# A change to a kernel

A Trainium2 kernel in Tile. Each change is traced through the code before it is run; then its result is given, and at the end why.

## The inputs

From the reference program:

~~~python
D_MODEL = 1024
BATCH = 1
SEQ = 512
DEPTH = 2
M_HEADS = 4
M_HEAD_DIM = 128
M_WIDTH = M_HEADS * M_HEAD_DIM
M_CONV = 4
M_CHUNK = 128
M_INIT = -1e30
ROPE_DIM = 64
ROPE_THETA = 10000.0
S_HEADS = 8
S_HEAD_DIM = ROPE_DIM
S_WIDTH = S_HEADS * S_HEAD_DIM
S_KV_RANK = 256
IDX_HEADS = 4
IDX_DIM = ROPE_DIM
IDX_TOPK_MAX = 256
S_QBLOCK = 64
DA_HEADS = 4
DA_HEAD_DIM = ROPE_DIM
DA_V_DIM = 2 * DA_HEAD_DIM
DA_WIDTH = DA_HEADS * DA_V_DIM
DA_QBLOCK = 128
N_BRANCH = 3
BRANCH_WIDTH = 512
FF_DIM = ((8 * D_MODEL + 3 * 256 - 1) // (3 * 256)) * 256
EPS = 1e-6
_SEG_SIZES = (
    2 * M_WIDTH,
    M_WIDTH,
    M_WIDTH,
    2 * M_HEADS,
    S_WIDTH,
    S_KV_RANK,
    IDX_HEADS * IDX_DIM,
    IDX_DIM,
    IDX_HEADS,
    2 * DA_HEADS * DA_HEAD_DIM,
    2 * DA_HEADS * DA_HEAD_DIM,
    DA_WIDTH,
    N_BRANCH * D_MODEL,
)
IN_COLS = sum(_SEG_SIZES)
EXPAND = 2
D_INNER = EXPAND * D_MODEL
NEG = -1e30
A_WIDTH = D_INNER // 2
POOL_SIZES = (2, 4, 8, 16)
B_GROUPS = 4
def setup_inputs(seed=0):
    out = dict(first_inputs(seed))
    for name, value in second_inputs(seed + 1).items():
        if name != "x":
            out[name + "_2"] = value
    return out
def setup_inputs(seed=0):
    import zlib
    import numpy as np
    out = dict(_drawn_inputs(seed))
    spreads = {}
    factors = {'b_gate': 6.873,
     'mlstm_conv_b': 3.14,
     'mlstm_norm_g': 5.177,
     'dsa_kv_norm_g': 8.0,
     'dsa_q_norm_g': 8.0,
     'dsa_k_norm_g': 8.0,
     'diff_q_norm_g': 4.37,
     'diff_k_norm_g': 4.245,
     'diff_lambda': 4.205,
     'diff_out_norm_g': 3.55,
     'even_norm_2': 7.877,
     'even_pool_scale_2': 8.0,
     'even_bs_2': 8.0,
     'odd_norm_2': 8.0}
    for name, (base, spread) in spreads.items():
        noise = np.random.default_rng([zlib.crc32(name.encode()), seed]).standard_normal(out[name].shape)
        drawn = base * np.exp(spread * noise) if base else spread * noise
        out[name] = __import__('jax').numpy.asarray(drawn.astype(out[name].dtype))
    for name, factor in factors.items():
        out[name] = (out[name] * factor).astype(out[name].dtype)
    return out
~~~

## The kernel

This version passes the check below. Parts that the changes do not touch are left out, as marked.

~~~python
import math
from contextlib import ExitStack
import concourse.bass as bass
import concourse.tile as tile
from concourse import mybir
from concourse._compat import with_exitstack
from concourse.masks import make_identity
FT = mybir.dt.float32
FR = mybir.dt.float32r
AF = mybir.ActivationFunctionType
OP = mybir.AluOpType
AX = mybir.AxisListType
P = 128
D = 1024
T = 512
NT = T // P
KD = D // P
# ... lines 18 to 32 left out
FREE = "free"
SPREAD = ("ld", "mc", "y", "md", "mk", "pad")
W_BUFS = 4
# ... lines 36 to 40 left out
LIMIT = 1200.0
# ... lines 42 to 63 left out
        self.done = self.free = False
# ... lines 65 to 73 left out
        self.done = v is self
# ... lines 75 to 83 left out
        self.at = self.net.now
# ... lines 85 to 90 left out
class Net:
    def __init__(self, ctx, tc, ins, out, dumps=None):
        self.tc, self.nc, self.ins, self.out = tc, Core(self, tc.nc), ins, out
# ... lines 94 to 98 left out
        self.tp = pool("tp")
        self.pp = pool("pp", space=bass.MemoryType.PSUM)
# ... lines 101 to 108 left out
        self.slots = {tag: [0.0] * n for tag, n in {**BUFS, **CAPS}.items()}
    def tile(self, pool, shape, tag, bufs, dt=FT):
        self.n += 1
        return pool.tile(list(shape), dt, name=f"{tag}_{self.n}", tag=tag, bufs=bufs)
    def buf(self, tag, shape=(P, T), dt=FT):
        return self.tile(self.tp, shape, tag, BUFS[tag], dt)
    def s4(self, shape=(P, 2, T), dt=FT):
        return self.buf("s4", shape, dt)
    def tmp(self, shape=(P, T)):
        return self.buf("tmp", shape)
# ... lines 119 to 122 left out
    def one(self, name, shape):
        return self.tile(self.tp, shape, name, 1)
    def ps(self, tag, shape=(P, T)):
        return self.tile(self.pp, shape, tag, {"g": 4, "s": 2, "t": 2}[tag])
    def scratch(self):
        return self.tile(self.dp, (NT, P, T), "scr", 48)
    def chunks(self, n):
        out = Chunks()
        for a in range(0, n, 2):
            w = min(2, n - a)
            hi, lo = self.s4((P, w, T), FR), self.s4((P, w, T), FR)
            out.pairs.append((hi, lo))
            out += [(hi[:, j, :], lo[:, j, :]) for j in range(w)]
        return out
# ... lines 137 to 167 left out
    def spawn(self, gen, rank=0, limit=LIMIT):
        s = Stream(self, gen, limit)
        s.rank = rank
        self.streams.append(s)
        self.streams.sort(key=lambda s: s.rank)
        return s
    def evac(self, gen):
        s = Stream(self, gen, 1e9)
        s.ready += LAG
        self.evacs.append(s)
        return s
    def run(self, gens, width):
        gens, live = list(gens), []
        while gens or live:
            live = [s for s in live if not s.done]
            if gens and len(live) < width:
                live.append(Stream(self, gens.pop(0)))
            for s in live:
                s.advance()
            yield
# ... lines 188 to 200 left out
    def wait(self, *handles):
        for h in handles:
            while not h.over():
                self.idle()
    @staticmethod
    def until(*handles):
        while not all(h.over() for h in handles):
            yield
# ... lines 209 to 213 left out
    def take(self, **need):
        while not all(self.can(tag, n) for tag, n in need.items()):
            yield
        for tag, n in need.items():
            self.grab(tag, n)
    def step(self, **need):
        yield
        yield from self.take(**need)
    def give(self, tag, n=1, store=False):
        at = (self.cur.ready if self.cur else self.now) + (LOAD if store else 0.0)
        self.slots[tag] += [at] * n
# ... lines 225 to 228 left out
    def store(self, dst, src):
        s = self.cur
        ready = s.ready
        self.nc.sync.dma_start(dst, src)
        s.stored = s.ready
        s.ready = ready
    def want(self, key, w, r0, nk, c0, n, parts=None):
        step = max(1, 1024 // n)
        first = len(self.units)
        for k in range(0, nk, step):
            kn = min(step, nk - k)
            rows = w[r0 + k * P:r0 + (k + kn) * P, :]
            at, srcs = 0, []
            for c, width in parts or [(c0, n)]:
                srcs.append((at, width, rows[:, c:c + width].rearrange("(k p) n -> p k n", p=P)))
                at += width
            self.units.append([srcs, kn, n, None, 0.0, None])
        self.segs.append((key, first, len(self.units)))
    def want_panel(self, key, w, cols, q):
        first, tiles = len(self.units), {}
        nk = 1024 // q
        for loaded, summed, used, freed in (
                ("11", None, "11", ()), ("12", "12", "11", ()), ("22", "22", "11", ()), (None, None, "22", ()),
                (None, "22", "12", ("22", "12")), ("21", None, "21", ()), (None, "21", "11", ("21", "11"))):
            for h in range(4 // nk):
                src = None
                if loaded:
                    r, c = (loaded[0] == "2") * T + h * nk * P, cols[loaded[1] == "2"]
                    src = w[r:r + nk * P, c:c + q].rearrange("(k p) n -> p k n", p=P)
                of = lambda b: (b, h) if b else None
                self.units.append([[(0, q, src)], nk, q, None, 0.0,
                                   dict(tiles=tiles, load=of(loaded), add=of(summed), use=(used, h),
                                        free=[(b, h) for b in freed], added=False)])
        self.segs.append((key, first, len(self.units)))
# ... lines 263 to 270 left out
    def load_unit(self):
        u = self.units[self.loaded]
        if u[5]:
            b = u[5]["load"]
            if b:
                tag = self.raw_tag(b)
                self.grab(tag)
                S = (P, u[1], u[2])
                raw = self.s4(S) if tag == "sr" else self.tile(self.wp, S, "wraw", RAW_AHEAD)
                self.nc.sync.dma_start(raw, u[0][0][2])
                u[5]["tiles"][b] = (raw, self.arrive)
# ... lines 282 to 286 left out
        for at, width, src in u[0]:
# ... lines 288 to 290 left out
    def split_unit(self):
# ... lines 292 to 294 left out
        hi = self.tile(self.wp, (P, u[1], u[2]), "whi", W_BUFS, FR)
        lo = self.tile(self.wp, (P, u[1], u[2]), "wlo", W_BUFS, FR)
# ... lines 297 to 299 left out
            raw = u[5]["tiles"][u[5]["use"]][0]
# ... lines 301 to 305 left out
        same = ahead and u[5] and nxt[5]["use"] == u[5]["use"]
# ... lines 307 to 323 left out
            t = sp["tiles"][sp["use"]][0]
            self.nc.vector.tensor_add(t, t, sp["tiles"][sp["add"]][0])
# ... lines 326 to 335 left out
    def gemm(self, key, x, evac, side, order="split", before=None, ready=None):
# ... lines 337 to 342 left out
        at = [(u, j) for u in range(u0, u1) for j in range(self.units[u][1])]
# ... lines 344 to 349 left out
        elif order == "pair":
            steps = [(o, k, full) for k in ks for o in os[:2]] + [(o, k, full) for o in os[2:] for k in ks]
        elif order == "whole":
            steps = [(o, k, full) for o in os for k in ks]
        else:
            cut = next((k for k in ks if at[k][0] >= u0 + 2), nk)
            steps = [(o, k, full) for part in (ks[:cut], ks[cut:]) for o in os for k in part]
        last_of_unit = {at[k][0]: q for q, (o, k, t) in enumerate(steps)}
        last_of_out = {o: q for q, (o, k, t) in enumerate(steps)}
        ps, handles, begun = {}, {}, set()
        for q, (o, k, t) in enumerate(steps):
            u, j = at[k]
            if before:
                self.wait(*(before[o:o + 1] if side == "A" else before[t.start // P:t.stop // P]))
            if o not in ps:
                while len(self.outs) + len(ps) - len(handles) >= 4:
                    h = self.outs.pop(0)
# ... lines 367 to 371 left out
            if ready:
                self.wait(ready[k])
            wh, wl = self.units[u][3][j]
            xh, xl = x[k]
            s = slice(o * P, min((o + 1) * P, n) if side == "B" else (o + 1) * P)
# ... lines 377 to 382 left out
                nc.tensor.matmul(out, a, b, start=(k == 0 and p == 0), stop=(k == nk - 1 and p == 2))
            if last_of_unit[u] == q:
                self.used = u + 1
                self.slots["w"].append(self.now + LAG)
            if last_of_out[o] == q:
                handles[o] = self.evac(evac(o, ps[o]))
                self.outs.append(handles[o])
            self.advance()
        return [handles[o] for o in os]
    def x_blocks(self, out, spread=0):
# ... lines 393 to 418 stand in the diff
            nc.vector.tensor_sub(f, block(self.xh, i, k, k0), block(self.xh, 2, 1, k0))
            yield
# ... lines 421 to 428 stand in the diff
            nc.vector.scalar_tensor_tensor(f, f, -1.0, block(self.xh, 1, k, k0), op0=OP.mult, op1=OP.subtract)
            yield
            nc.vector.tensor_sub(f, f, block(self.xl, 1, k, k0))
            yield
        def part(k0):
            f = yield from difference(2, 2, k0)
            yield from keep("s1", f, k0)
            yield from negated_less(f, 1, k0)
# ... lines 437 to 454 stand in the diff
            if tag != "mc":
                self.give(tag, BUFS[tag])
    def panel(self, key, sx, store):
        nc = self.nc
        name, u0, u1 = self.segs[self.seg_at]
        assert name == key
        self.seg_at += 1
        q = T // 2
        def operand(what, k, t):
            ts = slice(t * P, (t + 1) * P)
            if what in sx:
                return [a[:, ts] for a in sx[what][k]]
            i, kk = int(what[1]) - 1, int(what[2]) - 1
            return [a[:, kk * 4 + k, i * q + t * P:i * q + (t + 1) * P] for a in (self.xh, self.xl)]
        def bank():
            while len(self.outs) + sum(h is None for h in live) >= 4:
                h = self.outs.pop(0)
# ... lines 472 to 475 left out
        live = []
# ... lines 477 to 479 left out
        def keep(what, ps):
            def gen(t):
                yield from self.take(tmp=1)
                kept[what, t] = self.tmp()
                nc.scalar.copy(kept[what, t], ps[t])
                yield FREE
            return gen
        def close(what, ps, half, i):
            def gen(t):
                y = kept[what, t]
                if what == "p1":
                    nc.vector.tensor_add(y, y, ps[t])
                    self.give("S")
                else:
                    nc.vector.scalar_tensor_tensor(y, y, -1.0, ps[t], op0=OP.mult, op1=OP.subtract)
                yield FREE
                store(half, i + t, y)
            return gen
        def last(t):
            yield from self.take(tmp=1)
            y = self.tmp()
            nc.scalar.copy(y, a[t])
            yield FREE
            store(0, 2 + t, y)
        pending = {}
        for what, ps, begins, ev in (("a11", a, True, keep("p1", a)), ("s1", b, True, keep("p5", b)),
                                     ("s2", a, False, keep("r2", a)), ("s4", b, False, close("r2", b, 1, 0)),
                                     ("s3", a, False, close("p5", a, 1, 2)), ("a12", c, True, close("p1", c, 0, 0)),
                                     ("a22", a, False, last)):
            if begins:
                if ps is c:
                    self.hold("S", 2)
# ... lines 512 to 518 left out
            hs = []
# ... lines 520 to 545 left out
    def panel_b(self, key, sx, after):
# ... lines 547 to 551 left out
        live, pending = [], {}
# ... lines 553 to 566 left out
        of = lambda ps, t: ps[:, t * q:(t + 1) * q]
# ... lines 568 to 591 left out
        done = {}
# ... lines 593 to 637 left out
    def split(self, hi, lo, src):
        self.nc.scalar.activation(hi, src, AF.Copy)
        self.nc.vector.tensor_sub(lo, src, hi.bitcast(FT))
# ... lines 641 to 656 left out
    def columns(self, src2d, rows, dst):
        nc = self.nc
        yield from self.take(tmp=1)
        t = self.tmp((P, P))
        nc.sync.dma_start(t[:rows, :], src2d)
        yield from self.step(t=1)
        tr = self.ps("t")
        nc.tensor.transpose(tr[:, :rows], t[:rows, :], self.ident[:rows, :rows])
        nc.vector.tensor_copy(dst, tr[:, :rows])
        self.give("t")
        self.give("tmp")
        yield
# ... lines 669 to 673 left out
    def ld(self, src, shape=(P, NT, P)):
        t = self.buf("ld", shape)
        self.nc.sync.dma_start(t, src)
        return t
    def silu2(self, dst, ps):
        self.nc.scalar.activation(dst, ps, AF.Tanh, scale=0.5)
        yield
        self.nc.vector.scalar_tensor_tensor(dst, dst, 1.0, ps, op0=OP.add, op1=OP.mult)
        yield FREE
    def setup(self):
        nc, ins = self.nc, self.ins
# ... lines 685 to 713 left out
        self.xT = [(self.xh[:, k, :], self.xl[:, k, :]) for k in range(KD)]
# ... lines 715 to 738 left out
        yield from self.take(tmp=2)
# ... lines 740 to 774 left out
        yield from self.take(tmp=2)
# ... lines 776 to 795 left out
    def rope(self, out3, z3, c2, s2, h, t2):
        nc = self.nc
        s4 = s2.rearrange("p (o t d) -> p o t d", o=1, t=2).to_broadcast([P, h, 2, 32])
# ... lines 799 to 804 left out
        yield from self.take(tmp=2)
# ... lines 806 to 819 left out
    def pair_load(self, scr, pair, tag="ld"):
# ... lines 821 to 824 left out
        yield from self.take(t=1)
# ... lines 826 to 832 left out
        yield from self.take(ld=3, y=1, qk=2)
# ... lines 834 to 854 left out
        ps = self.ps("s"), self.ps("s")
# ... lines 856 to 869 left out
    def transpose_probs(self, p, w):
        yield from self.take(t=1)
        tr = self.transposed([p[:, j * P:(j + 1) * P] for j in range(w // P)])
        self.give("s")
        pt = self.buf("pt")
# ... lines 875 to 878 left out
        yield from self.take(tmp=1)
# ... lines 880 to 887 left out
        yield from self.step(t=1)
# ... lines 889 to 891 left out
    def indexer(self, iq, ik, iw, out):
        nc = self.nc
        def part(i, pair):
            w = (i + 1) * P
            yield from self.take(s=2, S=2)
            rs = []
            for ps in self.two_scores(w, iq[pair], ik, i):
                rs.append(self.buf("s"))
                nc.scalar.activation(rs[-1][:, :w], ps[:, :w], AF.Relu)
                self.give("S")
            yield
            if pair == 0:
                out.append(self.tile(self.tp, (P, w), f"tk{i}", 1))
            while len(out) < i:
                yield
            wk = out[i - 1]
            for c, r in enumerate(rs):
                h = pair * 2 + c
                if h == 0:
                    nc.vector.tensor_scalar(wk, r[:, :w], iw[:, i, 0:1], 0.0, op0=OP.mult, op1=OP.add)
                else:
                    nc.vector.scalar_tensor_tensor(wk, r[:, :w], iw[:, i, h:h + 1], wk, op0=OP.mult, op1=OP.add)
                self.give("s")
            if pair == 1:
                dg = wk[:, i * P:w]
                nc.gpsimd.affine_select(dg, dg, pattern=[[-1, P]], compare_op=OP.is_ge, fill=-BIG,
                                        base=0, channel_multiplier=1)
        yield from self.run([part(i, pair) for i in range(1, NT) for pair in range(2)], 2)
# ... lines 920 to 930 left out
    def dsa(self, q, k, v, bias, out):
        nc = self.nc
        heads = {}
        def part(pair, i):
# ... lines 935 to 975 left out
        for pair in range(4):
# ... lines 977 to 981 left out
    def diff(self, q, k, v, lamn, gout, out):
        nc = self.nc
        heads = {}
        def part(h, i):
# ... lines 986 to 1004 left out
            pt = yield from self.transpose_probs(pr[0], w)
# ... lines 1006 to 1024 left out
    def conv_silu(self, ps, cw, cb, j, dst):
        nc = self.nc
        yield from self.take(tmp=2, pad=1)
# ... lines 1028 to 1031 left out
        nc.scalar.activation(y, ps, AF.Identity, bias=cb[:, j:j + 1], scale=cw[:, 3, j:j + 1])
# ... lines 1033 to 1037 left out
        th = self.tmp()
        nc.scalar.activation(th, y, AF.Tanh, scale=0.5)
        yield
        nc.vector.scalar_tensor_tensor(th, th, 1.0, y, op0=OP.add, op1=OP.mult)
# ... lines 1042 to 1045 left out
    def gates_if(self, gt, c, b, ct):
        nc = self.nc
        f = gt[:, :, 4:8]
        S = (P, NT, 4)
# ... lines 1050 to 1052 left out
        nc.scalar.activation(e, a, AF.Exp, scale=-1.0)
# ... lines 1054 to 1066 left out
        yield from self.step(t=1)
        ps = self.ps("t")
# ... lines 1069 to 1072 left out
        yield from self.step(t=1, tmp=1)
# ... lines 1074 to 1081 left out
    def mlstm(self, q, k, v, og, c, ct, b, out):
# ... lines 1083 to 1109 left out
        def body(n):
# ... lines 1111 to 1113 left out
            hs = lambda h: slice(h * P, (h + 1) * P)
# ... lines 1115 to 1236 left out
    def project(self, key, src, scale, after=None, ready=None):
# ... lines 1238 to 1245 left out
        for half in range(2):
# ... lines 1247 to 1259 left out
            def evac(i, ps, half=half, c=c, xo=xo, loads=loads):
                yield from self.until(loads[i])
                t = xo[i]
                nc.vector.scalar_tensor_tensor(t, ps, scale, t, op0=OP.mult, op1=OP.add)
                yield FREE
                self.store(new[i][:, c], t)
                if not after:
                    self.give("tmp", store=True)
                elif half == 0:
                    sums[i] = self.tile(self.tp, (P, 2), "sums", 5)
                    yield from self.take(tmp=1)
                    nc.scalar.activation(self.tmp(), t, AF.Square, accum_out=sums[i][:, 0:1])
                    self.give("tmp")
                else:
                    yield from after(i, sums[i])
            handles = new_h[half] = self.gemm((key, half), src, evac, "A", "whole" if half else "split", ready=ready)
        return handles
    def plan(self):
        ins, want = self.ins, self.want
        for li in range(2):
            w = ins["w_in"][li]
            wkv = ins["dsa_w_kv_up"][li]
            want("ckv", w, 0, KD, C_CKV, T)
            want("ik", w, 0, KD, 0, 76, parts=[(C_IK, 68), (C_IF, 8)])
            cols = {"dq": C_DQ, "dk": C_DK, "dv": C_DV, "mq": C_MQK, "mk": C_MQK + T, "mv": C_MV, "mo": C_MO, "sq": C_SQ}
            for item in MIXING:
                if item in cols:
                    want(item, w, 0, KD, cols[item], T)
                elif item in ("sk", "sv"):
                    want(item, wkv, 0, 2, 0 if item == "sk" else T, T)
                elif item[0] == "gate":
                    want(item, w, 0, KD, C_G + item[1] * D + item[2] * T, T)
                else:
                    for g in range(2):
                        want(("br", item[1], g), ins["w_branch"][li, item[1]], 0, 4, g * T, T)
            for half in range(2):
                want(("out", half), ins["w_out"][li], 0, KD, half * T, T)
            wg = ins["w_gate_up"][li]
            for f0, fn in FF_PARTS:
                for f in range(f0, f0 + fn, 2):
                    gate, up = f * P, FF + f * P
                    if f in FF_BLOCKS:
                        self.want_panel(("ff", f), wg, (up, gate), T // 2)
                    else:
                        want(("ff", f), wg, 0, KD, 0, T, [(gate, T // 2), (up, T // 2)])
                for half in range(2):
                    want((("down", f0), half), ins["w_down"][li], f0 * P, fn, half * T, T)
        w, wo = ins["even_w_in_2"][0], ins["even_w_out_2"][0]
        for half in range(2):
            want(("v", half), w, 0, KD, 3 * D + half * T, T)
        for g in range(2):
            want(("u", g), w, 0, KD, 2 * D + g * T, T)
            want(("gb", g), w, 0, KD, 4 * D + g * T, T)
        for half in range(2):
            want(("oe0", half), wo, D, KD, half * T, T)
        for g in range(2):
            want(("a", g), w, 0, KD, g * T, T)
            want(("ga", g), w, 0, KD, D + g * T, T)
            for gg in range(2):
                want(("pool", g, gg), ins["even_pool_w_2"][0, g * 2 + gg], 0, 2, 0, 256)
        for half in range(2):
            want(("oe1", half), wo, 0, KD, half * T, T)
        w, wo = ins["odd_w_in_2"][0], ins["odd_w_out_2"][0]
        o1 = 3 * NDIL * D
        o2 = o1 + D
        for half in range(2):
# ... lines 1326 to 1340 stand in the diff
        k["turn"], k["all"] = Mark(self, 4), Mark(self, 1)
        k["cw"], k["cb"], k["bg"] = self.one("cw", (P, 4, 8)), self.one("cb", (P, 8)), self.one("bg", (P, 24))
        k["lamn"] = self.one("lamn", (P, 1))
        k["ifb"], k["gkv"] = self.one("ifb", (P, 8)), self.one("gkv", (P, 256))
        self.bcast_load(k["gkv"], ins["dsa_kv_norm_g"][li])
        self.bcast_load(k["ifb"], ins["mlstm_gate_b"][li])
        cgs, sgs = self.lay((P, 4, NT, 64)), self.lay((P, 4, NT, 64))
        k["rope"] = {}
        todo = []
        for j, n in enumerate(("dsa_k", "diff_q", "diff_k", "dsa_q")):
# ... lines 1351 to 1354 left out
        k["gout"] = self.one("gout", (P, P))
        self.bcast_load(k["gout"], ins["diff_out_norm_g"][li])
        k["gm2"] = self.one("gm2", (P, T))
# ... lines 1358 to 1369 left out
        yield from self.columns(ins["mlstm_conv_w"][li].rearrange("a (j p) -> (a j) p", p=P), 32,
                                k["cw"].rearrange("p a j -> p (a j)"))
        yield from self.columns(ins["mlstm_conv_b"][li].rearrange("(j p) -> j p", p=P), 8, k["cb"])
        yield from self.columns(ins["b_gate"][li].rearrange("(j p) -> j p", p=P), 24, k["bg"])
        nc.vector.tensor_scalar(k["bg"], k["bg"], 0.5, None, op0=OP.mult)
        yield from self.take(tmp=2)
# ... lines 1376 to 1388 left out
        nc.vector.tensor_scalar(k["lamn"], k["lamn"], -init, None, op0=OP.add)
        k["all"].pass_one()
    def layer(self, li):
        nc, ins = self.nc, self.ins
        self.li = li
        if li == 0:
            self.spawn(self.layer_consts(0))
        ckvT = self.chunks(2)
        ck_hi, ck_lo = ckvT.pairs[0]
        iqs = [self.s4((P, 2, T), FR) for _ in range(2)]
        def evac(i, ps):
            ts = slice(i * P, (i + 1) * P)
            yield from self.take(tmp=2)
            sq = self.tmp()
            ss = self.small(1)
            nat = self.tmp((P, 4, P))
            nc.scalar.activation(sq[:, :256], ps[:, :256], AF.Square, accum_out=ss)
            self.rope(nat[:, 2:4, :].rearrange("p a (b d) -> p (a b) d", d=64),
                      ps[:, 256:].rearrange("p (h d) -> p h d", d=64), self.rc[:, i, :], self.rs[:, i, :], 4,
                      sq[:, 256:].rearrange("p (h d) -> p h d", d=64))
            self.give("tmp")
            r = self.rstd(ss, 1, 256)
            yield
            nc.vector.scalar_tensor_tensor(nat[:, 0:2, :].rearrange("p a b -> p (a b)"), ps[:, :256], r, self.k["gkv"],
                                           op0=OP.mult, op1=OP.mult)
            yield FREE
            yield from self.take(t=1)
            tr = self.transposed([nat[:, j, :] for j in range(4)]).rearrange("p (a t) -> p a t", t=P)
            self.give("tmp")
            self.split(ck_hi[:, :, ts], ck_lo[:, :, ts], tr[:, 0:2, :])
            for pr in range(2):
                self.split(iqs[pr][:, 0, ts], iqs[pr][:, 1, ts], tr[:, 2 + pr, :])
            self.give("t")
        h1 = self.gemm("ckv", self.xT, evac, "A", "split" if li == 0 else "pair", self.normed)
# ... lines 1423 to 1425 left out
        def evac(o, ps):
# ... lines 1427 to 1453 left out
        def heads(name, scr):
            def evac(i, ps):
                yield from self.until(self.k["turn"])
                cg, sg = self.k["rope"][name]
                yield from self.head_norm_rope(ps, cg[:, i, :], sg[:, i, :], scr[i])
            return evac
        def plain(scr):
            def evac(i, ps):
                yield from self.take(tmp=1)
                nat = self.tmp()
                nc.scalar.copy(nat, ps)
                yield FREE
                self.store(scr[i], nat)
                self.give("tmp", store=True)
# ... lines 1468 to 1470 left out
        def out_gate(scr):
            def evac(i, ps):
                yield from self.take(tmp=1)
                og = self.tmp()
                nc.scalar.activation(og, ps, AF.Tanh, scale=0.5)
                yield FREE
                nc.vector.scalar_tensor_tensor(og, og, 1.0, self.k["gm2"], op0=OP.add, op1=OP.mult)
                yield
                self.store(scr[i], og)
                self.give("tmp", store=True)
# ... lines 1481 to 1492 left out
        ct = self.tile(self.dp, (NT, 4, P), "ct", 2)
# ... lines 1494 to 1497 left out
        mq, mk, mv, mo, sq, yc, ya, yb = (self.scratch() for _ in range(8))
# ... lines 1499 to 1531 left out
        for item in MIXING:
            if item != "dq":
                self.wait(self.k["all"])
# ... lines 1535 to 1545 left out
        sx = {}
        self.spawn(self.x_blocks(sx, 4))
        for f0, fn in FF_PARTS:
            hT = self.chunks(fn)
            hh = []
            for f in range(f0, f0 + fn, 2):
# ... lines 1552 to 1554 left out
                def gate(o, ps, gates=gates, marks=marks, blocks=blocks):
                    if blocks:
                        gates[o] = ps
                        yield from self.take(s=1)
                        th = self.buf("s")
# ... lines 1560 to 1596 left out
        if consts:
            self.wait(consts)
        self.dump(f"x{li}", self.x[0])
    def gate(self, br, g):
        scr = self.scratch()
        def evac(o, ps):
            yield from self.take(tmp=1)
            th = self.tmp()
            j = br * KD + g * 4 + o
            self.nc.scalar.activation(th, ps, AF.Tanh, bias=self.k["bg"][:, j:j + 1], scale=0.5)
            yield FREE
            self.store(scr[o], th)
            self.give("tmp", store=True)
        return scr, self.gemm(("gate", br, g), self.xT, evac, "B")
    def branch(self, br, yT, hy, gates):
# ... lines 1612 to 1620 left out
        th = [None] * KD
        def load_gate(j):
            scr, hg = gates[j // 4]
# ... lines 1624 to 1628 left out
        self.wait(hy)
        ht = [self.evac(load_gate(j)) for j in range(KD)]
        for g in range(2):
            def evac(o, ps, g=g):
                j = g * 4 + o
                multiplied.pass_one()
                yield from self.until(ht[j])
                acc = self.acc[j]
                t = acc if first else th[j]
                nc.vector.scalar_tensor_tensor(t, th[j], 1.0, ps, op0=OP.add, op1=OP.mult)
                yield FREE
                if last:
                    nc.vector.tensor_add(t, acc, t)
                    yield
                    if j >= 6:
                        yield from self.until(multiplied)
                    if j % 2 == 0:
                        self.outs_s4 = self.s4(dt=FR), self.s4(dt=FR)
                    out[j] = [a[:, j % 2, :] for a in self.outs_s4]
                    self.split(*out[j], t)
                elif not first:
                    nc.vector.tensor_add(acc, acc, t)
                self.give("tmp")
# ... lines 1652 to 1657 left out
    def even(self):
        nc, ins = self.nc, self.ins
        v = [self.s4((P, D)) for _ in range(NT)]
        hv = []
        for half in range(2):
            def evac(i, ps, half=half):
                nc.scalar.copy(v[i][:, half * T:(half + 1) * T], ps)
                yield FREE
# ... lines 1666 to 1701 left out
        hy = []
        for g in range(2):
# ... lines 1704 to 1708 left out
            def evac_g(o, ps, g=g, hu=hu):
                yield from self.take(s=1)
                t = self.buf("s")
                yield from self.silu2(t, ps)
                yield from self.until(hu[o])
                nc.vector.tensor_mul(t, t, um[g * 4 + o])
                self.give("tmp")
                yield
                self.split(*y[g * 4 + o], t)
                self.give("s")
# ... lines 1719 to 1722 left out
        hy = []
        for g in range(2):
            pooled = self.chunks(4)
            sg = [None] * 4
            def evac_a(o, ps, g=g, pooled=pooled):
                grp = g * 2 + o // 2
                win = POOLS[grp]
                pad = 16
# ... lines 1731 to 1736 left out
                while st < win:
                    nx = self.buf("md" if st in (1, 4) else "mk", (P, T + pad))
                    if 2 * st < win:
                        nc.vector.memset(nx[:, :pad], 0.0)
                    nc.vector.tensor_add(nx[:, pad:], cur[:, pad:], cur[:, pad - st:pad - st + T])
                    cur, st = nx, st * 2
                yield from self.take(s=1)
                t = self.buf("s")
                e = self.small(16)
                nc.vector.tensor_mul(e, cur[:, pad:pad + 16], inv[:, grp, :])
                nc.vector.scalar_tensor_tensor(t, cur[:, pad:], 1.0 / win, a[:, pad:], op0=OP.mult, op1=OP.subtract)
                nc.vector.tensor_sub(t[:, :16], e, a[:, pad:pad + 16])
                self.give("md")
                self.give("mk")
                self.give("pad")
                yield
                self.split(*pooled[o], t)
                self.give("s")
            def evac_ga(o, ps, sg=sg):
                yield from self.take(tmp=1)
                sg[o] = self.tmp()
                yield from self.silu2(sg[o], ps)
            hp = self.gemm(("a", g), self.xT, evac_a, "B")
            hg = self.gemm(("ga", g), self.xT, evac_ga, "B")
            for gg in range(2):
                grp = g * 2 + gg
                def evac_p(o, ps, grp=grp, gg=gg, sg=sg, hg=hg):
                    cc = grp * 2 + o
                    yield from self.until(hg[gg * 2 + o])
                    t = sg[gg * 2 + o]
                    nc.vector.scalar_tensor_tensor(t, ps, psc[:, cc:cc + 1], t, op0=OP.mult, op1=OP.mult)
                    yield FREE
                    self.split(*y[cc], t)
                    self.give("tmp")
                hy += self.gemm(("pool", g, gg), pooled[gg * 2:gg * 2 + 2], evac_p, "B",
                                ready=hp[gg * 2:gg * 2 + 2])
        gb = self.gains(ins["odd_norm_2"][0])
        self.normed = self.project("oe1", y, 0.5, lambda i, ss: self.norm_tile(i, gb, ss), hy)
        self.dump("xe", self.x[0])
    def odd(self):
        nc, ins = self.nc, self.ins
        scale = P ** -0.5
        dist = self.lay((P, T))
        nc.sync.dma_start(dist, ins["dist"])
        vs = [[self.scratch() for _ in range(2)] for _ in range(NDIL)]
        gcs = [self.scratch() for _ in range(2)]
        hv = [[], []]
        sx = {}
        self.spawn(self.x_blocks(sx))
        for half in range(2):
            def evac(o, ps, half=half):
                yield from self.take(tmp=1)
                sg = self.tmp()
                yield from self.silu2(sg, ps)
                self.store(gcs[half][o], sg)
                self.give("tmp", store=True)
            hv[half] += self.gemm(("gc", half), self.xT, evac, "B", *(() if half else ("halves", self.normed)))
        for g in range(NDIL):
            def put(half, i, t, g=g):
                self.store(vs[g][half][i], t)
                self.give("tmp", store=True)
# ... lines 1798 to 1803 stand in the diff
        def slot(sl, qk, ready, scored):
            half, o = divmod(sl, 4)
            cs = slice(o * P, (o + 1) * P)
            yield from self.until(*ready)
            yield from self.take(ld=3, y=1, mk=1, bias=1)
            v = [self.ld(vs[g][half][:, :, cs].rearrange("i (q r) c -> (i q) r c", r=4) if g else
                         vs[g][half][:, :, cs].rearrange("i p c -> p i c")) for g in range(NDIL)]
            bias = self.lay((P, T))
            for g in range(NDIL):
                slope = float(2.0 ** (-8.0 * (g * SLOTS + sl + 1) / (NDIL * SLOTS)))
                nc.vector.tensor_scalar(bias[:, cols[g]], dist[:, cols[g]], -slope / scale, None, op0=OP.mult)
            ys = self.buf("y", (P, NT, P)), self.buf("mk", (P, NT, P))
            own = self.tile(self.tp, (P, 2, 2, 4, 2), "own", 2)
            yield
            def part(i):
                ts = slice(i * P, (i + 1) * P)
                yield from self.take(s=1, S=1)
# ... lines 1821 to 1828 left out
                scored.pass_one()
                yield
                s = self.buf("s")
                sides = ((slice(0, w0), slice(256 - w0, 256)), (slice(256, T), slice(256, T)))
                for e, (c, b) in enumerate(sides):
                    nc.vector.tensor_tensor_reduce(s[:, c], ps[:, c], bias[:, b], -scale, BIG, op0=OP.add, op1=OP.min,
                                                   accum_out=own[:, e, 0, i, 0:1])
                self.give("S")
                yield
                for e, (c, b) in enumerate(sides):
                    nc.scalar.activation(s[:, c], s[:, c], AF.Exp, bias=own[:, e, 0, i, 0:1], scale=-1.0,
                                         accum_out=own[:, e, 0, i, 1:2])
                yield from self.step(t2=1, pt=1)
# ... lines 1842 to 1846 left out
                pt = self.buf("pt")
                for c in (slice(0, T),) if w0 == 256 else (sides[0][0], sides[1][0]):
                    nc.scalar.copy(pt[:, c], tr[:, c])
                self.give("t2")
                yield from self.step(t1=1)
                yp = self.ps("t")
                for j in range(w0 // P):
                    nc.tensor.matmul(yp[:, :P], pt[:, blocks[j]], v[0][:, j0 + j, :], start=(j == 0),
                                     stop=(j == w0 // P - 1))
                for g in (1, 2):
                    nc.tensor.matmul(yp[:, P:2 * P], pt[:, cols[g]], v[g][:, i, :], start=(g == 1), stop=(g == 2))
                self.give("pt")
                yield
                for e in range(2):
                    nc.scalar.copy(ys[e][:, i, :], yp[:, e * P:(e + 1) * P])
                self.give("t1")
            yield from self.run([part(i) for i in range(NT)], 3)
            self.give("bias")
            self.give("ld", 3)
# ... lines 1866 to 1872 left out
            nc.sync.dma_start(sg, gcs[half][o])
# ... lines 1874 to 1890 left out
            yield from self.step(t2=1)
            t = self.tmp()
            tr = self.transposed([ys[0][:, i, :] for i in range(NT)])
            nc.scalar.copy(t, tr)
            self.give("t2")
            self.give("y")
            yield from self.step(t2=1)
            tr = self.transposed([ys[1][:, i, :] for i in range(NT)])
            t3 = t.rearrange("p (q r) -> p r q", r=4)
            nc.vector.tensor_add(t3, t3, tr.rearrange("p (r q) -> p r q", r=4))
            self.give("t2")
            self.give("mk")
            nc.vector.tensor_mul(t, t, sg)
            self.give("tmp")
# ... lines 1905 to 1913 stand in the diff
                self.wait(scored[sl - 2])
            st = [(self.s4(dt=FR), self.s4()) for _ in range(2)]
            ready = []
            for part in range(2):
                def evac(o, ps, part=part, st=st):
                    if o == 0:
                        self.split(st[part][0][:, 0, :], st[part][0][:, 1, :], ps)
                    else:
                        nc.scalar.copy(st[part][1][:, o - 1, :].rearrange("p (r q) -> p r q", r=4),
                                       ps.rearrange("p (q r) -> p r q", r=4))
                    yield FREE
                ready += self.gemm(("qk", sl, part), self.xT, evac, "B")
            if sl == 0:
                ready += hv[0]
            if sl == 4:
# ... lines 1929 to 1988 stand in the diff
        self.dump("xo", self.x[0])
@with_exitstack
def network(ctx: ExitStack, tc: tile.TileContext, ins, out, dumps=None):
    net = Net(ctx, tc, ins, out, dumps)
    net.plan()
    ctx.enter_context(tc.manual_schedule())
    net.setup()
    for li in range(2):
        net.layer(li)
    net.even()
    net.odd()
def constants():
# ... lines 2001 to 2011 left out
    dist = [np.where((d0 >= 0) & (d0 <= 128), d0, far)]
    dist += [np.where((d >= 0) & (d % r == 0), d, far) for r in DILS[1:]]
# ... lines 2014 to 2019 left out
_INS = ['x', 'norm_mix_g', 'w_in', 'b_gate', 'mlstm_conv_w', 'mlstm_conv_b', 'mlstm_gate_b', 'mlstm_norm_g',
# ... lines 2021 to 2023 left out
        'odd_norm_2', 'odd_w_in_2', 'odd_conv_w_2', 'odd_w_out_2', 'final_norm_2']
def kernel(**inputs):
# ... lines 2026 to 2030 left out
    given.update(constants())
    arrays, ins = {}, {}
    for n, a in given.items():
        arrays[f"in_{n}_dram"] = a
        ins[n] = nc.dram_tensor(f"in_{n}_dram", a.shape, mybir.dt.from_np(a.dtype), kind="ExternalInput").ap()
    out = nc.dram_tensor("out_0_dram", (1, T, D), FT, kind="ExternalOutput").ap()
# ... lines 2037 to 2040 left out
~~~

## The check

Each version is built for the chip and then run in the instruction-level simulator with its race detector on. The run must end, and the outputs must be finite and agree with the reference within bounds. A version can fail by a data race, a semaphore race, a deadlock, NaN or inf, wrong values, a read of memory that it has not written, or a refusal by the build. The simulator fills memory that was never written with NaN and refuses most reads of bytes that still belong to an earlier tile. Tile gives a tile its slot at its first write; tiles of one tag take their slots in the order in which the code first writes them, while other ready work may be reordered; a deadlock over slots is found when the kernel is built.

## Change 1, to the kernel above

~~~diff
--- before.py
+++ after.py
@@ -393,26 +393,29 @@
         nc = self.nc
         yield from self.until(*self.normed)
         q = T // 2
-        step = 2 if spread else 4
-        S = (P, step, q)
-        block = lambda t, i, k, k0: t.bitcast(FT)[:, (k - 1) * 4 + k0:(k - 1) * 4 + k0 + step, (i - 1) * q:i * q]
+        S = (P, 2, q)
+        block = lambda t, i, k, k0: t.bitcast(FT)[:, (k - 1) * 4 + k0:(k - 1) * 4 + k0 + 2, (i - 1) * q:i * q]
         tags = [tag for tag in SPREAD for _ in range(BUFS[tag])]
+        self.give("sr", spread or 4)
         if spread:
-            self.give("sr", spread)
             yield from self.take(**{tag: BUFS[tag] for tag in SPREAD if tag != "mc"})
-        room = lambda: self.buf(tags.pop(), S, FR) if spread else self.s4(S, FR)
+        whole = {}
+        def room(name, k0):
+            if spread:
+                return self.buf(tags.pop(), S, FR), self.buf(tags.pop(), S, FR)
+            if name not in whole:
+                whole[name] = self.s4((P, 4, q), FR), self.s4((P, 4, q), FR)
+            return [t[:, k0:k0 + 2, :] for t in whole[name]]
         def scratch():
-            if spread:
-                yield from self.take(s=1)
-                return self.buf("s", S)
-            return self.s4(S)
+            yield from self.take(s=1)
+            return self.buf("s", S)
         def keep(name, f, k0):
-            hi, lo = room(), room()
+            hi, lo = room(name, k0)
             nc.scalar.activation(hi, f, AF.Copy)
             yield
             nc.vector.tensor_sub(lo, f, hi.bitcast(FT))
             yield
-            out.setdefault(name, {}).update((k0 + k, (hi[:, k, :], lo[:, k, :])) for k in range(step))
+            out.setdefault(name, {}).update((k0 + k, (hi[:, k, :], lo[:, k, :])) for k in range(2))
         def difference(i, k, k0):
             f = yield from scratch()
             g = yield from scratch()
@@ -421,8 +424,7 @@
             nc.vector.tensor_sub(g, block(self.xl, i, k, k0), block(self.xl, 2, 1, k0))
             yield
             nc.vector.tensor_add(f, f, g)
-            if spread:
-                self.give("s")
+            self.give("s")
             yield
             return f
         def negated_less(f, k, k0):
@@ -437,18 +439,11 @@
             yield from keep("s2", f, k0)
             yield from negated_less(f, 2, k0)
             yield from keep("s4", f, k0)
-            if spread:
-                self.give("s")
+            self.give("s")
             f = yield from difference(1, 1, k0)
             yield from keep("s3", f, k0)
-            if spread:
-                self.give("s")
-        if spread:
-            yield from self.run([part(0), part(2)], 2)
-        else:
-            yield from part(0)
-        if not spread:
-            self.give("sr", 4)
+            self.give("s")
+        yield from self.run([part(0), part(2)], 2)
     def x_blocks_over(self):
         self.slots["sr"].clear()
         for tag in SPREAD:
@@ -1326,15 +1321,18 @@
             want(("gc", half), w, 0, KD, o1 + half * T, T)
         for g in range(NDIL):
             self.want_panel(("ov", g), w, [(2 * NDIL + g) * D + h * T for h in range(2)], T)
+        for seg in (1, 2, 0, 3):
+            c = o2 + seg * D + T
+            self.want_panel(("d", seg, 1), w, (c, c + 2 * P), 2 * P)
         for sl in range(SLOTS):
             for part in range(2):
                 want(("qk", sl, part), w, 0, KD, 0, NDIL * P,
                      parts=[((part * NDIL + g) * D + sl * P, P) for g in range(NDIL)])
-        for g in range(2):
-            for seg in (1, 2, 0, 3):
-                want(("d", seg, g), w, 0, KD, o2 + seg * D + g * T, T)
+        for seg in (1, 2, 0, 3):
+            want(("d", seg, 0), w, 0, KD, o2 + seg * D, T)
+        for g in (1, 0):
             for half in range(2):
-                want(("oo1" if g == 0 else "oo0", half), wo, g * D, KD, half * T, T)
+                want(("oo1" if g else "oo0", half), wo, (1 - g) * D, KD, half * T, T)
     def layer_consts(self, li):
         nc, ins = self.nc, self.ins
         k = self.k = {}
@@ -1798,6 +1796,52 @@
             h = self.panel(("ov", g), sx, put)
             hv[0] += h
             hv[1] += h
+        cw = self.one("cw", (P, 4, 8))
+        hc = self.spawn(self.columns(ins["odd_conv_w_2"][0].rearrange("a (j p) -> (a j) p", p=P), 24,
+                                     cw[:, 0:3, :].rearrange("p a j -> p (a j)")))
+        def conv(z, t, j):
+            nc.scalar.activation(t, z[:, 0:T], AF.Copy, scale=cw[:, 0, j:j + 1])
+            yield
+            for a in range(1, 3):
+                nc.vector.scalar_tensor_tensor(t, z[:, a:a + T], cw[:, a, j:j + 1], t, op0=OP.mult, op1=OP.add)
+            self.give("pad")
+        yd = self.scratch()
+        where = lambda o: "s" if o > 1 else "tmp"
+        ct, hs = [None] * 4, {}
+        def early_c(o, t):
+            ct[o] = t
+            yield
+        def early_x(o, t):
+            yield from self.until(hc, hs[1][o])
+            yield from self.take(pad=1)
+            z = self.buf("pad", (P, T + 16))
+            nc.vector.memset(z[:, :2], 0.0)
+            nc.vector.tensor_mul(z[:, 2:2 + T], ct[o], t)
+            self.give(where(o))
+            yield
+            yield from conv(z, ct[o], 4 + o)
+        def early_b(o, t):
+            yield from self.until(hs[2][o])
+            nc.vector.tensor_mul(ct[o], ct[o], t)
+            self.give(where(o))
+            yield
+        def early_g(o, t):
+            yield from self.take(pt=1)
+            th = self.buf("pt")
+            nc.scalar.activation(th, t, AF.Tanh, scale=0.5)
+            yield
+            nc.vector.scalar_tensor_tensor(t, th, 1.0, t, op0=OP.add, op1=OP.mult)
+            self.give("pt")
+            yield
+            yield from self.until(hs[0][o])
+            nc.vector.tensor_mul(t, t, ct[o])
+            self.give(where(o))
+            yield
+            self.store(yd[o], t)
+            self.give(where(o), store=True)
+        for seg, ev in ((1, early_c), (2, early_x), (0, early_b), (3, early_g)):
+            hs[seg] = self.panel_b(("d", seg, 1), sx, ev)
+        h1 = hs[3]
         del sx
         ycs = [self.scratch() for _ in range(2)]
         cols = (slice(0, 256), slice(256, 384), slice(384, 512))
@@ -1905,9 +1949,6 @@
             yield
             self.store(ycs[half][o], t)
             self.give("tmp", store=True)
-        cw = self.one("cw", (P, 4, 8))
-        hc = self.spawn(self.columns(ins["odd_conv_w_2"][0].rearrange("a (j p) -> (a j) p", p=P), 24,
-                                     cw[:, 0:3, :].rearrange("p a j -> p (a j)")))
         done, scored = [], []
         for sl in range(SLOTS):
             if sl > 1:
@@ -1929,60 +1970,51 @@
                 ready += hv[1]
             scored.append(Mark(self, NT))
             done.append(self.spawn(slot(sl, st, ready, scored[-1])))
-        self.wait(scored[-2], hc)
-        y = self.chunks(KD)
-        hy = []
-        for g in range(2):
-            if g == 1:
-                self.project("oo1", yc, 0.5, None, hr)
-            ct = [None] * 4
-            hs = {}
-            def evac_c(o, ps, ct=ct):
-                yield from self.take(tmp=1)
-                ct[o] = self.tmp()
-                nc.scalar.copy(ct[o], ps)
-                yield FREE
-            def evac_x(o, ps, g=g, ct=ct, hs=hs):
-                yield from self.until(hs[1][o])
-                yield from self.take(pad=1)
-                z = self.buf("pad", (P, T + 16))
-                nc.vector.memset(z[:, :2], 0.0)
-                nc.vector.tensor_mul(z[:, 2:2 + T], ct[o], ps)
-                t = ct[o]
-                j = g * 4 + o
-                yield FREE
-                nc.scalar.activation(t, z[:, 0:T], AF.Copy, scale=cw[:, 0, j:j + 1])
-                yield
-                for a in range(1, 3):
-                    nc.vector.scalar_tensor_tensor(t, z[:, a:a + T], cw[:, a, j:j + 1], t, op0=OP.mult, op1=OP.add)
-                self.give("pad")
-            def evac_b(o, ps, ct=ct, hs=hs):
-                yield from self.until(hs[2][o])
-                nc.vector.tensor_mul(ct[o], ct[o], ps)
-                yield FREE
-            def evac_g(o, ps, g=g, ct=ct, hs=hs):
-                yield from self.take(s=1)
-                t = self.buf("s")
-                yield from self.silu2(t, ps)
-                yield from self.until(hs[0][o])
-                nc.vector.tensor_mul(t, t, ct[o])
-                self.give("tmp")
-                yield
-                self.split(*y[g * 4 + o], t)
-                self.give("s")
-            for seg, ev in ((1, evac_c), (2, evac_x), (0, evac_b), (3, evac_g)):
-                if (seg, g) == (3, 0):
-                    self.wait(done[-1])
-                    yc = self.chunks(KD)
-                    def reload(cc):
-                        yield from self.take(ld=1)
-                        t = self.ld(ycs[cc // 4][cc % 4], (P, T))
-                        yield
-                        self.split(*yc[cc], t)
-                        self.give("ld")
-                    hr = [self.spawn(reload(cc)) for cc in range(KD)]
-                hs[seg] = self.gemm(("d", seg, g), self.xT, ev, "B")
-            hy += hs[3]
+        self.wait(scored[-2])
+        y = self.chunks(4)
+        ct, hs = [None] * 4, {}
+        def reload(pair, scr):
+            yield from self.take(ld=1)
+            t = self.ld(scr, (P, T))
+            yield
+            self.split(*pair, t)
+            self.give("ld")
+        def evac_c(o, ps):
+            yield from self.take(tmp=1)
+            ct[o] = self.tmp()
+            nc.scalar.copy(ct[o], ps)
+            yield FREE
+        def evac_x(o, ps):
+            yield from self.until(hs[1][o])
+            yield from self.take(pad=1)
+            z = self.buf("pad", (P, T + 16))
+            nc.vector.memset(z[:, :2], 0.0)
+            nc.vector.tensor_mul(z[:, 2:2 + T], ct[o], ps)
+            yield FREE
+            yield from conv(z, ct[o], o)
+        def evac_b(o, ps):
+            yield from self.until(hs[2][o])
+            nc.vector.tensor_mul(ct[o], ct[o], ps)
+            yield FREE
+        def evac_g(o, ps):
+            yield from self.take(s=1)
+            t = self.buf("s")
+            yield from self.silu2(t, ps)
+            yield from self.until(hs[0][o])
+            nc.vector.tensor_mul(t, t, ct[o])
+            self.give("tmp")
+            yield
+            self.split(*y[o], t)
+            self.give("s")
+        for seg, ev in ((1, evac_c), (2, evac_x), (0, evac_b), (3, evac_g)):
+            if seg == 3:
+                self.wait(done[-1])
+                yc = self.chunks(KD)
+                hr = [self.spawn(reload(yc[cc], ycs[cc // 4][cc % 4])) for cc in range(KD)]
+            hs[seg] = self.gemm(("d", seg, 0), self.xT, ev, "B")
+        self.project("oo1", yc, 0.5, None, hr)
+        y += self.chunks(4)
+        hy = hs[3] + [self.evac(reload(y[4 + o], yd[o])) for o in range(4)]
         gb = self.gains(ins["final_norm_2"])
         h = self.project("oo0", y, 0.5, lambda i, ss: self.out_tile(i, gb, ss), hy)
         self.wait(*h)
~~~

### Trace

**Step 1. The hunks.**
- `x_blocks` body: unit shape becomes `(P, 2, q)`. `sr` credits are given first. Results with `spread=0` go into whole `(P, 4, q)` `s4` tiles sliced by `k0`. Scratch is always tag `s`.
- `difference`, `part`: `give("s")` is unconditional. `part(0)` and `part(2)` always run two wide.
- `plan`: four `("d", seg, 1)` panels follow `ov`, then `qk`, `("d", seg, 0)`, `oo1`, `oo0`.
- `odd`, before `del sx`: `cw` and `hc` move here. New: `conv`, `yd`, `where`, `early_*`, four `panel_b` calls.
- `odd` tail: only group 0 remains a gemm. `y` is built in two halves, the second reloaded from `yd`.

**Step 2. `x_blocks`, values and shapes.** `odd` calls `x_blocks(sx)`, so `spread` is 0. On the first trip, `k0=0`: `block` takes k-tiles 0..1 of half `k`, and `f` is `(P, 2, 256)` in an `s` slot. `keep("s1", f, 0)` finds no `whole["s1"]`, makes two `(P, 4, 256)` tiles, and returns slices `0:2`. With `k0=2` the slices are `2:4`. `out[name]` gets keys 0,1 from one part and 2,3 from the other. Each `hi[:, k, :]` is `(P, 256)`, the shape used before. `hi.bitcast(FT)` is now on a slice, as `split` already does with `ck_hi[:, :, ts]`. Every byte of the eight whole tiles is written: four names, two parts.

**Step 3. Can the early `sr` credit overfill `s4`?** Formerly: 4 names × hi,lo = 8 tiles, plus 4 scratch tiles (`f`, `g` in each of two `difference` calls), then 4 credits for raw weights. Now: 8 whole tiles plus at most 4 raws. Both peak at 12. The scratch left the tag, so raws may start at once. The even block's `y` feeds the `oe1` project, whose handles are `self.normed`, and `yield from self.until(*self.normed)` comes before `give`. Its readers are therefore in the code by then. The count closes.

**Step 4. Can scratch in `s` starve?** Each part holds `f`, takes `g`, gives `g` after the add, and gives `f` at its end. Two parts need at most four. With three slots, one part gets `g` and finishes. The indexer holds two per part, two wide, and `layer` already calls `x_blocks(sx, 4)` through this route. The concurrent `gc` evacuation uses `tmp`.

**Step 5. Plan against execution.** Code order is `gc`, `ov`, `d` panels 1,2,0,3, `qk` for eight slots, `d` group 0 in order 1,2,0,3, `oo1`, `oo0`. The plan has that order. For g=1, `oo1` takes rows `(1-1)*D = 0`; for g=0, `oo0` takes rows `D`. The old rows were the same. For the panels, `c = o2 + seg*D + 512` with blocks at `c` and `c+256`; `q=256` gives `nk=4`, exactly the FF panel's `T // 2`. `whi`/`wlo` stay 1024 elements per partition.

**Step 6. `panel_b` contract.** Its body is mostly left out: the tags of `t`, the numbering of `o` and the returned list cannot be read. The diff's `where` (o of 0,1 in `tmp`; 2,3 in `s`) is an assumption that the printed lines neither refute nor prove.

**Step 7. The early chain, o=0.** `early_c` keeps `t` as `ct[0]`. `early_x` waits for `hc` and `hs[1][0]`; `hs[1]` is assigned before panel 2 begins. It clears columns 0..1 of `z`, fills 2..513 and gives back `t`. `conv` reads `z[:, 0:512]`, `1:513`, `2:514`, all written. `cw` index `4+o` runs 4..7, the channels at offset 512. `early_b` waits for `hs[2][o]`, and `early_g` for `hs[0][o]`. Its `(tanh + 1) * t` matches `silu2`, and `project` keeps the 0.5. Operands are fp32 in SBUF on ScalarE and VectorE, with a `[P,1]` scale, as the old code had.

**Step 8. Slot cycle among `tmp`, `s`, `pad`, `pt`?** After segment 1, `ct` holds 2 `tmp` and 2 `s`. Each later segment adds 2 and 2 for `t`, given back by `early_x`, `early_b` or `early_g`. That makes 4 of `s`, what the indexer's two parts hold. For `tmp`, `panel.keep` alone holds six. `early_x` waits on `hc`, which needs one `tmp` and one `t`; it is spawned before the panels, and `put` returns its `tmp` on store. `pad` returns after `conv`, `pt` inside `early_g` before its wait. No closed cycle appears in the printed lines. The counts in `BUFS` are left out.

**Step 9. Closures over rebound names.** `early_*` read `ct` and `hs` from `odd`'s scope, and the tail rebinds both. Could an early generator still be pending? Rebinding follows `self.wait(scored[-2])`, after the scores of at least seven slots and all `qk` gemms. The early work has only local waits, already satisfiable, so it should have ended. There is no explicit wait: `h1 = hs[3]` is assigned and never awaited. This is a scheduling margin, not a closed proof.

**Step 10. `yd` read before its store?** `reload(y[4 + o], yd[o])` is issued after all slots, group 0 and `oo1`. The same margin puts `self.store(yd[o], t)` earlier in the code. Then Tile tracks the DRAM write and the later read and waits for the store's completion; the Trainium skill's DMA page requires such a completion wait, since one queue does not order a read after an earlier write.

**Step 11. Tail slots.** When slot 7 is still live it holds 4 `s4`; the first half of `y` adds 4 only once segment 3's `evac_g` writes it, after `wait(done[-1])`. After `wait(done[-1])`, `yc` takes 8, so 4+8=12. The second half of `y` is created after `project("oo1", ...)` has issued its matmuls, so it takes slots `yc` releases. Formerly the second half of `y` was likewise first written after `oo1`. `hy` has 4+4=8 handles for eight k. `y +=` extends the list only; `gemm` reads `x[k]`, and `pairs` is not used there. The reloads take `ld` singly and give it back; `gemm` waits on `ready[k]`, and `wait` idles the net so evacuations advance.

**Step 12. Removed waits.** The old `wait(..., hc)` is replaced by `until(hc, ...)` in `early_x`; group 0's `evac_x` runs far later. `cw` reuses a one-buffer tag whose earlier readers are in the layers and in `even`. `st` in `s4` follows `del sx`, when the panels' matmuls have been issued.

**Step 13. Weighing.** No certain fault was met. The riskiest new access is the load of `yd[o]` without awaiting `h1`; its position after the slots and `oo1`, with Tile's DRAM dependency, is what covers it. Next is the hidden convention of `panel_b`, where a mistake would give a deadlock or wrong values. The forecast is a pass.

Verdict before the run: it passes the check (chance of passing: 75 in 100).

### Result

The version passed the check.

## Why change 1 passed

A near version deadlocked:

~~~text
DeadlockException: Deadlock detected!
Tile s4_5122_26291 (needed by I-27157, InstActivation from kernel.py::51) is waiting for a slot of tag 's4' of pool 'tp' (bufs=12); all of that tag's slots are held by s4_5118_26287, s4_5119_26288, s4_5120_26289, s4_5121_26290, s4_5218_26869, s4_5219_26870, s4_5220_26871, s4_5221_26872, s4_5222_26873, s4_5223_26874, s4_5224_26875, s4_5225_26876.
Tile g_5282_27216 (needed by I-27217, InstMatmult from kernel.py::51) is waiting for a slot of tag 'g' of pool 'pp' (bufs=4); all of that tag's slots are held by g_5257_27053, g_5266_27086, g_5272_27112, g_5273_27125.
[cut]
~~~

From that version to this one:

~~~diff
--- before.py
+++ after.py
@@ -1972,5 +1972,5 @@
             done.append(self.spawn(slot(sl, st, ready, scored[-1])))
         self.wait(scored[-2])
-        y = self.chunks(KD)
+        y = self.chunks(4)
         ct, hs = [None] * 4, {}
         def reload(pair, scr):
@@ -2013,6 +2013,7 @@
                 hr = [self.spawn(reload(yc[cc], ycs[cc // 4][cc % 4])) for cc in range(KD)]
             hs[seg] = self.gemm(("d", seg, 0), self.xT, ev, "B")
-        hy = hs[3] + [self.spawn(reload(y[4 + o], yd[o])) for o in range(4)]
         self.project("oo1", yc, 0.5, None, hr)
+        y += self.chunks(4)
+        hy = hs[3] + [self.evac(reload(y[4 + o], yd[o])) for o in range(4)]
         gb = self.gains(ins["final_norm_2"])
         h = self.project("oo0", y, 0.5, lambda i, ss: self.out_tile(i, gb, ss), hy)
~~~

The risky place is the second half of `y`. Once `yc = self.chunks(KD)` is filled, tag `s4` is full: 4 tiles for the first half of `y` and 8 for `yc` make the message's `bufs=12`. The next first write in that tag can only take a slot that `yc` releases, and the last readers of `yc` are the `oo1` matmuls.

The version is right because `self.project("oo1", yc, 0.5, None, hr)` now stands before the reloads of `yd`. Every matmul reading `yc` is then earlier in the code than the `self.split(*pair, t)` that first writes the new tiles.

The near version spawned those reloads before `oo1`. In its message `s4_5122_26291`, the fifth of the eight tiles of `y`, waits in an `InstActivation`. The holders are `s4_5118_26287` to `s4_5121_26290` (first half of `y`) and eight consecutive tiles from `s4_5218_26869`, which fit `yc`. A matmul also waits for tag `g`, all 4 slots held. Likely the early split blocked the evacuations that free those banks, so `oo1` could not finish with `yc`; the cut message does not show that link.

The rule comes from the statement of the check: a slot is given at first write. Moving `self.chunks(4)` alone would therefore not order the writes. The kernel before the change also made `y = self.chunks(KD)` early, but called `project("oo1", ...)` before group 1 wrote its half.

On a chip. No chip run of this version is shown, and a pass in the simulator leaves that open.

The trace in hindsight. The forecast was right. Step 11 decided it: its "4+8=12" equals the printed limit, and it placed the second half of `y` after the `oo1` matmuls. It did not name the cycle that an earlier write would close. 

Step 6 rested on the left-out body of `panel_b`, step 8 on the unprinted `BUFS` counts. The pass settles both for this build, along with the `yd` order of step 10. The rebinding of `ct` and `hs` in step 9 did no harm in this run, but no printed wait on `h1` guards it.

To carry over. When a change moves reloads into a full tag around a stage whose matmuls free that tag, and `tc.manual_schedule()` holds the engines to the code order, check that the first write of each new tile comes after the code of those matmuls, wherever the `tile()` call stands.
